# A change to a kernel

A Trainium2 kernel in raw Bass for eight cores. Each change is traced through the code before it is run; then its result is given, and at the end why.

## The inputs

From the reference program:

~~~python
D_MODEL = 1024
BATCH = 32
SEQ = 2048
DEPTH = 1
DEC_BATCH = 32
DEC_SEQ = 16
PAST_LEN = 2048
CHUNK = 64
LRU_WIDTH = D_MODEL // 2
ATTN_WIDTH = D_MODEL - LRU_WIDTH
HEAD_DIM = 64
N_HEADS = ATTN_WIDTH // HEAD_DIM
N_LRU_BLOCKS = 8
LRU_BLOCK = LRU_WIDTH // N_LRU_BLOCKS
CONV_WIDTH = 4
LRU_C = 8.0
LEFT_CHUNKS = 8
BAND = (LEFT_CHUNKS + 1) * CHUNK
MAX_REL = 128
D_FF = ((8 * D_MODEL // 3 + 255) // 256) * 256
IN_COLS = 2 * LRU_WIDTH + 3 * ATTN_WIDTH
EPS = 1e-6
CACHE_ROWS = min(LEFT_CHUNKS * CHUNK, PAST_LEN)
def setup_inputs(seed: int = 0) -> dict:
    key = jax.random.key(seed)
    ks = jax.random.split(key, 24)
    f32 = jnp.float32
    def nrm(k, shape, s):
        return s * jax.random.normal(k, shape, f32)
    u = jax.random.uniform(ks[14], (DEPTH, LRU_WIDTH), f32, 0.9, 0.999)
    s = u ** (1.0 / LRU_C)
    lam = jnp.log(s) - jnp.log1p(-s)
    return {
        'x_prompt': nrm(ks[0], (BATCH, SEQ, D_MODEL), 1.0),
        'x_sample': nrm(ks[1], (DEC_BATCH, DEC_SEQ, D_MODEL), 1.0),
        'state_conv': nrm(ks[2], (DEPTH, DEC_BATCH, CONV_WIDTH - 1, LRU_WIDTH), 1.0),
        'state_lru': nrm(ks[3], (DEPTH, DEC_BATCH, LRU_WIDTH), 0.5),
        'cache_k': nrm(ks[4], (DEPTH, DEC_BATCH, CACHE_ROWS, N_HEADS, HEAD_DIM), 1.0),
        'cache_v': nrm(ks[5], (DEPTH, DEC_BATCH, CACHE_ROWS, N_HEADS, HEAD_DIM), 1.0),
        'norm_mix': 1.0 + nrm(ks[6], (DEPTH, D_MODEL), 0.05),
        'w_in': nrm(ks[7], (DEPTH, D_MODEL, IN_COLS), D_MODEL ** -0.5),
        'conv_w': nrm(ks[8], (DEPTH, CONV_WIDTH, LRU_WIDTH), CONV_WIDTH ** -0.5),
        'conv_b': nrm(ks[9], (DEPTH, LRU_WIDTH), 0.02),
        'lru_wa': nrm(ks[10], (DEPTH, N_LRU_BLOCKS, LRU_BLOCK, LRU_BLOCK), LRU_BLOCK ** -0.5),
        'lru_ba': nrm(ks[11], (DEPTH, LRU_WIDTH), 0.02),
        'lru_wx': nrm(ks[12], (DEPTH, N_LRU_BLOCKS, LRU_BLOCK, LRU_BLOCK), LRU_BLOCK ** -0.5),
        'lru_bx': nrm(ks[13], (DEPTH, LRU_WIDTH), 0.02),
        'lru_lambda': lam,
        'rel_bias': nrm(ks[15], (DEPTH, N_HEADS, 2 * MAX_REL + 1), 0.1),
        'norm_lru_out': 1.0 + nrm(ks[16], (DEPTH, LRU_WIDTH), 0.05),
        'norm_attn_out': 1.0 + nrm(ks[17], (DEPTH, ATTN_WIDTH), 0.05),
        'w_out': nrm(ks[18], (DEPTH, D_MODEL, D_MODEL), D_MODEL ** -0.5),
        'norm_ffn': 1.0 + nrm(ks[19], (DEPTH, D_MODEL), 0.05),
        'w_gate': nrm(ks[20], (DEPTH, D_MODEL, D_FF), D_MODEL ** -0.5),
        'w_up': nrm(ks[21], (DEPTH, D_MODEL, D_FF), D_MODEL ** -0.5),
        'w_down': nrm(ks[22], (DEPTH, D_FF, D_MODEL), D_FF ** -0.5),
        'norm_final': 1.0 + nrm(ks[23], (D_MODEL,), 0.05),
    }
~~~

## The kernel

This version passes the check below. Parts that the changes do not touch are left out, as marked.

~~~python
import numpy as np
from contextlib import ExitStack
import concourse.bass as bass
import concourse.mybir as mybir
from concourse.bass_utils import run_bass_kernel_spmd
F32 = mybir.dt.float32
BF16 = mybir.dt.bfloat16
AF = mybir.ActivationFunctionType
ALU = mybir.AluOpType
D = 1024
LW = 512
DFF = 2816
NF = 22
INC = 2560
EPS = 1e-6
NEG = -30000.0
NCD = dict(allow_slow_non_contiguous=True)
C0 = 0.7978845608028654
C1 = 0.7978845608028654 * 0.044715
B_IN = [0, 1, 2, 3]
B_INV = 4
B_INK = 5
B_OUT = [6, 7]
B_GU = list(range(8, 19))
B_DN = list(range(19, 25))
NBLK = 25
NFW = 5
NMW = 5
NSLOTS = 66
NCAST = 14
SS1, R1, SS2, R2, SS3, R3, SSA, SL0, RL, SCA = (0, 4, 8, 12, 16, 20, 24, 28, 32, 36)
T1C, T2C, T3C, TAC, TLC, RS, SQL = (40, 44, 48, 52, 56, 60, 68)
IN_ORDER = {"p": [0, 1, 4, 5, 2, 3, 6, 7, 8, 9, 10, 11, 12, 13, 14, 15],
            "s": [8, 9, 10, 11, 12, 13, 14, 15, 0, 1, 4, 5, 2, 3, 6, 7]}
def tiles_of(NSEQ, SEQ, NS, DSEQ):
    NT = SEQ // 512
    tiles = []
    for s in range(NSEQ):
        for t in range(NT):
            tiles.append(dict(kind="p", s=s, t=t, nb=4, nr=128, ntok=512, nseg=1, L=512, last=(t == NT - 1),
                              row0=s * SEQ + t * 512, woff=(t % 2) * 512, vblk=[(4 * t + b) % 8 for b in range(4)]))
    tiles.append(dict(kind="s", s=0, t=0, nb=1, nr=NS * DSEQ, ntok=NS * DSEQ, nseg=NS, L=DSEQ, last=True, row0=0,
                      woff=512, vblk=[4]))
    return tiles
def casts_of(late_k):
    gu = [(g, i) for i in range(NF // 2) for g in "gu"]
    order = [("in", i) for i in (0, 2, 1, 3, 4, 5, 6, 7)] + [("v", 0), ("v", 1)] + [("out", i) for i in range(4)]
    ks, dn = [("k", 0), ("k", 1)], [("dn", half, i) for half in range(2) for i in range(6)]
    return order + (gu + dn + ks if late_k else gu[:16] + ks + gu[16:] + dn)
def cast_slots(n):
    at = [(0, -1)] * NCAST + [(0, s) for s in range(15, NSLOTS, 3)]
    return at + [(1, 2 * i) for i in range(n - len(at))]
def units_of(T, NS):
# ... lines 54 to 59 left out
    else:
        for sq in range(NS):
            for hg in range(2):
                out += [(sq, hg, cb, sq == 0 and cb == 0, False) for cb in range(4)]
        out += [(NS, hg, 4, False, True) for hg in range(2)]
    return out
def rounds_of(T, NS):
    us = units_of(T, NS)
    if T["kind"] == "s":
        return [[i, i + 1] for i in range(0, len(us), 2)] + [[]]
    out = []
    for i, (m, hg, kb, fst, lst) in enumerate(us):
        if fst or len(out[-1]) == 3:
            out.append([])
        out[-1].append(i)
    return out + [[]]
def plan_of(T, NS):
    plan = [[] for _ in range(NSLOTS)]
    def put(s, *step):
        plan[s].append(step)
# ... lines 80 to 131 left out
    if prompt:
        for i in range(len(rounds_of(T, NS))):
            first = [step for step in plan[34 + i] if step[0] in ("v", "o")]
            plan[34 + i] = first + [("att", i)] + [step for step in plan[34 + i] if step[0] not in ("v", "o")]
    return plan
def build(NSEQ, SEQ, NS, DSEQ=16):
    nc = bass.Bass("TRN2", target_bir_lowering=False)
    dt = lambda n, s, k="ExternalInput", d=F32: nc.dram_tensor(n, s, d, kind=k).ap()
    xp = dt("x_prompt", [NSEQ * SEQ, D])
    xs = dt("x_sample", [NS * DSEQ, D])
    state_conv = dt("state_conv", [NS, 3, LW])
# ... lines 143 to 163 left out
    O = "ExternalOutput"
# ... lines 165 to 176 left out
    tiles = tiles_of(NSEQ, SEQ, NS, DSEQ)
    J = len(tiles)
    BLK, UN, GRP, KV, LAST = [0], [0], [0], [0], [0]
# ... lines 180 to 185 left out
    GW = [8 * sum(T["last"] * T["nseg"] for T in tiles[:j]) for j in range(J + 1)]
# ... lines 187 to 190 left out
    def chunk(j, s):
        return ("gu"[s % 2], s // 2) if s < 2 * NF else ("d", (s - 2 * NF) // 11, (s - 2 * NF) % 11)
    fturn, mturn, mpos, xturn, fn, mn, mlast = {}, {}, {}, {}, [0] * 4, [0] * 3, 0
    f_loads, m_loads, now = [], [], 0
    def take_f(key, bank):
        fturn[key] = (bank, fn[bank])
        fn[bank] += 1
    def take_m(key, nbank):
        nonlocal mlast
        mlast = (mlast + 1) % nbank
        mturn[key] = (mlast, mn[mlast])
        mpos[key] = now
        mn[mlast] += 1
    xload_at = {}
    for p in range(J + 2):
        for s in range(NSLOTS):
            now += 1
            if p >= 2 and s < tiles[p - 2]["nb"]:
                xturn["n3", p - 2, s] = len(xturn)
            if p < J and 5 <= s < 5 + tiles[p]["nb"]:
                xload_at[p, s - 5] = now
            if 1 <= p <= J:
                j, ck = p - 1, chunk(p - 1, s)
# ... lines 214 to 219 left out
                        for b in range(tiles[j]["nb"]):
# ... lines 221 to 225 left out
            for step in mix(p, s):
# ... lines 227 to 235 left out
                        take_m(("s", p, i), nbank)
                if kind in ("sq1", "sq2"):
                    xturn["t" + kind[2], p, a[0]] = len(xturn)
                if kind == "ckx":
                    xturn["ck", p, a[0], a[1]] = len(xturn)
                if kind == "in" and a[0] % 2 == 0:
                    m_loads.append([(p, "in", a[0] // 2), ("in", p, a[0] + 1)])
                if kind in ("v", "k") and a[0] == 0:
                    for half in range(2):
                        m_loads.append([(p, kind, half), (kind, p, tiles[p]["nb"] - 1)])
                if kind == "o" and a == (0, 0):
                    for half in range(4):
                        m_loads.append([(p, "out", half), ("o", p, tiles[p]["nb"] - 1, 1)])
    xorder = list(xturn)
    casts = casts_of(SEQ >= 1536)
    cast_no = {key: i for i, key in enumerate(casts)}
    cast_at = cast_slots(len(casts))
    castpos = lambda key: NSLOTS * cast_at[cast_no[key]][0] + cast_at[cast_no[key]][1] + 9
    fslot = {l[0]: i for i, l in enumerate(f_loads)}
    mslot = {l[0]: i for i, l in enumerate(m_loads)}
    order = [(max(f_loads[i - NFW][2] if i >= NFW else 0, castpos(f_loads[i][0][1:]) if f_loads[i][0][0] == 0 else 0), 1,
              i, ("f", i)) for i in range(len(f_loads))]
    order += [(mpos[m_loads[i - NMW][1]] if i >= NMW else 0, 0, i, ("m", i)) for i in range(len(m_loads))]
    slot0 = xload_at[J - 1, 0] - 5
    order += [(slot0 + 5, -2, 0, ("state",))]
    for sq in range(NS):
        for half in range(2):
            order += [(slot0 + (28 + 7 * (sq - 1) + half if sq else 10), 2, half, ("ck", sq, half)),
                      (slot0 + (31 + 7 * (sq - 1) + half if sq else 10), 3, half, ("cv", sq, half))]
    order = [o[3] for o in sorted(order, key=lambda o: o[:3])]
    with ExitStack() as es:
        sb = lambda n, s, d=F32: es.enter_context(nc.sbuf_tensor(n, s, d))
        sem = lambda n: es.enter_context(nc.semaphore(n))
        fw = sb("fw", [128, NFW, 2048], BF16)
        mw = sb("mw", [128, NMW, 2048], BF16)
        X = sb("X", [128, 2, 4, D])
        actT = sb("actT", [128, 8, 512], BF16)
        ffnT = sb("ffnT", [128, 8, 512], BF16)
        hT = sb("hT", [128, NF, 512], BF16)
        tmp = sb("tmp", [128, 2, 4, 512])
        upre = sb("upre", [128, 4, 515])
        gbuf = sb("gbuf", [128, 4, 512])
        qT = sb("qT", [128, 8, 512], BF16)
        kT = sb("kT", [128, 4, 1024], BF16)
        vext = sb("vext", [128, 8, 8, 66], BF16)
        ucb = sb("ucb", [128, 2, 512], BF16)
        y2 = sb("y2", [128, 2, 512], BF16)
# ... lines 283 to 290 left out
        gfin = sb("gfin", [128, D])
        gw = sb("gw", [128, 2, 4, 128], BF16)
        ident = sb("ident", [128, 128], BF16)
        turned = sb("turned", [128, 128], BF16)
        ones = sb("ones", [128, 2], BF16)
        cst = sb("cst", [128, 64])
        st = sb("st", [128, 96])
        hprev = sb("hprev", [128, 4, 4])
        tails = sb("tails", [128, 2, 32])
        rowsT = sb("rowsT", [128, 2, 32])
        gains = sb("gains", [128, 3, 8])
        pp = lambda n: es.enter_context(nc.psum_tensor(n, [128, 512], F32))
        psF = [pp("psF%d" % i) for i in range(4)]
        psM = [pp("psM%d" % i) for i in range(3)]
        psO = pp("psO")
        CW = lambda j, c: cst[:, j * 4 + c: j * 4 + c + 1]
        CB = lambda c: cst[:, 16 + c: 17 + c]
        HBA = lambda c: cst[:, 20 + c: 21 + c]
        HBX = lambda c: cst[:, 24 + c: 25 + c]
        C8 = lambda c: cst[:, 28 + c: 29 + c]
        HC8 = lambda c: cst[:, 32 + c: 33 + c]
        EM05 = cst[:, 40:41]
        EP05 = cst[:, 41:42]
        s_x0, s_x = [sem("x0%d" % b) for b in range(4)], [sem("x%d" % b) for b in range(4)]
        s_ext, s_bias, s_gfin, g_mask, d_ident = sem("ext"), sem("bias"), sem("gfin"), sem("g_mask"), sem("d_ident")
        s_cast = [sem("cast%d" % i) for i in range(NCAST)]
        w_in_r = w_in.rearrange("(k p) c -> p k c", p=128)
        w_out_r = w_out.rearrange("(k p) c -> p k c", p=128)
        w_gu_r = {"g": w_gate.rearrange("(k p) c -> p k c", p=128), "u": w_up.rearrange("(k p) c -> p k c", p=128)}
        w_d_r = w_down.rearrange("(k p) c -> p k c", p=128)
        def scratch(key):
            kind, *i = key
            if kind == "dn":
                w = 2048 if i[1] < 5 else 1024
                return wsc[B_DN[i[1]]][:, i[0] * w:(i[0] + 1) * w]
            blk = {"in": B_IN[i[0] // 2 % 4], "v": B_INV, "k": B_INK, "out": B_OUT[i[0] // 2 % 2], "g": B_GU[i[0] % 11],
                   "u": B_GU[i[0] % 11]}[kind]
            h = {"g": 0, "u": 1}.get(kind, i[0] % 2)
            return wsc[blk][:, h * 2048:(h + 1) * 2048]
        def original(key):
            kind, *i = key
            if kind == "dn":
                return w_d_r[:, 4 * i[1]:min(4 * i[1] + 4, NF), i[0] * 512:(i[0] + 1) * 512]
            if kind in "gu":
                return w_gu_r[kind][:, :, i[0] * 256:(i[0] + 1) * 256]
            if kind == "in":
                return w_in_r[:, :, i[0] * 256:(i[0] + 1) * 256]
            if kind == "out":
                return w_out_r[:, 2 * i[0]:2 * i[0] + 2, :]
            c0 = 2048 if kind == "v" else 1536
            return w_in_r[:, 4 * i[0]:4 * i[0] + 4, c0:c0 + 512]
        def cast(g, n):
            if n >= NCAST:
                g.wait_ge(s_cast[n % NCAST], 16 * (n // NCAST))
            w = original(casts[n])
            g.dma_start(out=scratch(casts[n]).rearrange("p (k c) -> p k c", k=w.shape[1]), in_=w).then_inc(s_cast[n % NCAST], 16)
# ... lines 347 to 349 left out
        E8 = scr[0:8, 1, :]
        u_rows, u_misc, u_e8, u_cols, u_cst, u_gains = (sem("u_" + n) for n in ("rows", "misc", "e8", "cols", "cst", "gains"))
        u_clr, u_gst, u_id, u_half, u_lam, u_ext = (sem("u_" + n) for n in ("clr", "gst", "id", "half", "lam", "ext"))
        vectors = [(conv_w.rearrange("j (c p) -> (j c) p", p=128), 0)]
        vectors += [(w.rearrange("(c p) -> c p", p=128), r) for w, r in
                    [(conv_b, 16), (lru_ba, 20), (lru_bx, 24), (lru_lambda, 28),
                     (norm_mix, 32), (norm_ffn, 40), (norm_lru_out, 48), (norm_attn_out, 52)]]
        def setup_sync(sp):
            for w, r in vectors[5:]:
                if r == 32:
                    sp.wait_ge(u_clr, 1)
                sp.dma_start(out=rows[r:r + w.shape[0], :], in_=w).then_inc(u_rows, 16)
            for b in range(4):
                sp.dma_start(out=X[:, 0, b, :], in_=xp[b * 128:(b + 1) * 128, :]).then_inc(s_x0[b], 16)
            sp.wait_ge(u_ext, 2)
            sp.dma_start(out=ext, in_=E8[:, 0:400]).then_inc(s_ext, 16)
        def setup_gpsimd(g):
            for n in range(4):
# ... lines 368 to 428 left out
        block = es.enter_context(nc.Block())
        s_f = [sem("f%d" % i) for i in range(NFW)]
        s_m = [sem("m%d" % i) for i in range(NMW)]
        s_y = [sem("y%d" % b) for b in range(4)]
        s_k, s_v, s_state, s_tail = sem("k"), sem("v"), sem("state"), sem("tail")
        s_ck, s_cv = [sem("ck%d" % h) for h in range(2)], [sem("cv%d" % h) for h in range(2)]
        f_filled = [sem("f_filled%d" % i) for i in range(4)]
        f_taken = [sem("f_taken%d" % i) for i in range(4)]
        m_filled = [sem("m_filled%d" % i) for i in range(3)]
        m_taken = [sem("m_taken%d" % i) for i in range(3)]
        p_pv, p_dn = sem("p_pv"), sem("p_dn")
        a_sq1, a_ucb, a_gsq, a_e1, a_e2, a_tg, a_sqrt, a_sqA, a_sq2, a_tanh, a_sq3, a_cv = (
            sem("a_" + n) for n in ("sq1", "ucb", "gsq", "e1", "e2", "tg", "sqrt", "sqA", "sq2", "tanh", "sq3", "cv"))
        d_xs1, d_cv, d_iu, d_gl, d_b, d_scan, d_yl, d_rc, d_fin, d_ssl, d_yab, d_xs2, d_y, d_ck, d_tail, d_st = (
            sem("d_" + n) for n in ("xs1", "conv", "iu", "gl", "b", "scan", "yl", "rc", "fin", "ssl", "yab", "xs2", "y", "ck", "tail", "st"))
        g_t1, g_r1, g_hist, g_g1, g_g2, g_hp, g_y2, g_rl, g_sql, g_ta, g_sa, g_sca, g_t2, g_r2, g_t3, g_r3, g_z, g_w, g_si, g_yl = (
            sem("g_" + n) for n in ("t1", "r1", "hist", "g1", "g2", "hp", "y2", "rl", "sql", "ta", "sa", "sca", "t2",
                                    "r2", "t3", "r3", "z", "w", "si", "yl"))
        uv = lambda T, c: upre[:, c, 0:T["nseg"] * (3 + T["L"])].rearrange("p (s l) -> p s l", s=T["nseg"])
# ... lines 448 to 451 left out
        V = lambda T, c, k: tmp[:, c % 2, k - 1, 0:T["ntok"]]
        yv = lambda c: gbuf[:, c, :].bitcast(BF16)[:, 0:512]
        def kvst(T, which, b):
            if which == "k":
                return ya[0:T["nr"], b, :]
            return upre[0:T["nr"], b, 3:515] if T["kind"] == "p" else ya[0:T["nr"], 3, :]
# ... lines 458 to 460 left out
        CV = lambda sg: 12 * (sg % 2)
        HV = lambda sg: 24 + 4 * (sg % 2)
        def tail_views(conv, lru, nseg):
            out = []
            for kb in range((nseg + 1) // 2):
                n = min(2, nseg - 2 * kb)
                cr = conv[2 * kb:2 * kb + n].rearrange("s j (c p) -> (s j c) p", p=128)
                hr = lru[2 * kb:2 * kb + n].rearrange("s (c p) -> (s c) p", p=128)
                for g in range(4):
                    out.append((cr[:, 32 * g:32 * g + 32], rowsT[32 * g:32 * g + 12 * n, kb, :]))
                    out.append((hr[:, 32 * g:32 * g + 32], rowsT[32 * g + 24:32 * g + 24 + 4 * n, kb, :]))
            return out
        def wait_filled(e, key):
            e.wait_ge(m_filled[mturn[key][0]], mturn[key][1] + 1)
        def wait_taken(e, key):
            e.wait_ge(m_taken[mturn[key][0]], mturn[key][1] + 1)
        def wait_ffilled(e, key):
            e.wait_ge(f_filled[fturn[key][0]], fturn[key][1] + 1)
        def wait_ftaken(e, key):
            e.wait_ge(f_taken[fturn[key][0]], fturn[key][1] + 1)
        def wait_xsb(e, key):
            i = xturn[key] - 2
            if i >= 0:
                old = xorder[i]
                if old[0] == "n3":
                    e.wait_ge(a_sq3, BLK[old[1]] + old[2] + 1)
                else:
                    wait_filled(e, old)
        @block.tensor
        def _(pe):
            pe.wait_ge(d_ident, 1)
            def free(key):
                if mturn[key][1]:
                    pe.wait_ge(m_taken[mturn[key][0]], mturn[key][1])
                return mturn[key][0]
            def f_free(key):
                if fturn[key][1]:
                    pe.wait_ge(f_taken[fturn[key][0]], fturn[key][1])
                return fturn[key][0]
            def f_loaded(*blk):
                pe.wait_ge(s_f[fslot[blk] % NFW], 16 * (fslot[blk] // NFW + 1))
            def m_loaded(*blk):
                pe.wait_ge(s_m[mslot[blk] % NMW], 16 * (mslot[blk] // NMW + 1))
            def transposes(key, signal, at, nr):
                pe.wait_ge(signal, at)
                t = free(key)
                q = xturn[key] % 2
                for k in range(8):
                    i = pe.transpose(out=bf8(t)[:, k, 0:nr], in_=xsb[0:nr, q, k * 128:(k + 1) * 128],
                                     identity=ident[0:nr, 0:nr])
                i.then_inc(m_filled[t], 1)
            def feed_forward(j, s):
                T = tiles[j]
# ... lines 514 to 527 left out
                else:
# ... lines 529 to 535 left out
                    for b in range(nb):
# ... lines 537 to 542 left out
                        if c == 10:
                            i.then_inc(f_filled[t], 1)
                        elif b == nb - 1 and c % 2:
                            i.then_inc(p_dn, 1)
            def project(p, T, m):
                TS = slice(0, T["ntok"])
                if m == (8 if T["kind"] == "s" else 0):
                    for b in range(T["nb"]):
                        wait_taken(pe, ("t1", p, b))
                if m % 2 == 0:
                    m_loaded(p, "in", m // 2)
                wv = mw[:, mslot[p, "in", m // 2] % NMW, :].rearrange("p (k a c) -> p a k c", k=8, a=2)
                t = free(("in", p, m))
                for k in range(8):
                    i = pe.matmul(psM[t][:, TS], lhsT=wv[:, m % 2, k, :], rhs=actT[:, k, TS], start=(k == 0), stop=(k == 7))
                i.then_inc(m_filled[t], 1)
            def rows(p, T, which, b):
                nr = T["nr"]
                if b == 0:
                    m_loaded(p, which, 0)
                    m_loaded(p, which, 1)
                t = free((which, p, b))
                for k in range(8):
                    wv = mw[:, mslot[p, which, k // 4] % NMW, :].rearrange("p (k c) -> p k c", k=4)
                    i = pe.matmul(psM[t][0:nr, :], lhsT=actT[:, k, b * 128:b * 128 + nr], rhs=wv[:, k % 4, :],
                                  start=(k == 0), stop=(k == 7))
                i.then_inc(m_filled[t], 1)
            def gates(p, T, c):
                TS = slice(0, T["ntok"])
                pe.wait_ge(a_ucb, 4 * p + c + 1)
                for i in range(2):
                    t = free(("ga", p, c, i))
                    pe.matmul(psM[t][:, TS], lhsT=gw[:, i, c, :], rhs=ucb[:, c % 2, TS], start=True,
                              stop=True).then_inc(m_filled[t], 1)
            def squares(p, T, pr):
                nr = T["nr"]
                pe.wait_ge(g_y2, 4 * p + 2 * pr + 2)
                t = free(("ssl", p, pr))
                for b in range(T["nb"]):
                    for q in range(2):
                        i = pe.matmul(psM[t][0:nr, b:b + 1], lhsT=y2[:, q, b * 128:b * 128 + nr], rhs=ones[:, 0:1],
                                      start=(q == 0), stop=(q == 1), skip_group_check=True)
                i.then_inc(m_filled[t], 1)
            def scores(p, T, u):
# ... lines 587 to 599 left out
                for pair in range(2):
                    hp = hg * 2 + pair
                    i = pe.matmul(sv[0:nk, 2 * pair:2 * pair + 2, 0:ncol], lhsT=kT[:, hp, kcol:kcol + nk],
                                  rhs=qT[:, 2 * hp:2 * hp + 2, qs], start=(pair == 0), stop=(bias is None and pair == 1),
                                  skip_group_check=True)
                if bias is not None:
# ... lines 606 to 608 left out
            def values(p, T, u):
# ... lines 610 to 625 left out
                ov = o[:, 0:260].rearrange("p (h d) -> p h d", h=4)
                pu = pT0[:] if T["kind"] == "p" and kb == 0 else pT[:, (UN[p] + u) % 4, :]
                for jj in range(4):
                    i = pe.matmul(ov[0:w, jj, :], lhsT=pu[0:nk, jj * w:(jj + 1) * w],
                                  rhs=vext[0:nk, vb, hg * 4 + jj, 0:65], start=(fst and jj == 0), stop=(lst and jj == 3),
                                  skip_group_check=True)
                i.then_inc(p_pv, 1)
            def attention(p, T, i):
# ... lines 634 to 641 left out
                for u in rounds[p][i]:
                    if T["kind"] == "s" and u % 8 == 0 and u < 8 * NS:
                        for half in range(2):
                            wait_taken(pe, ("ck", p, u // 8, half))
                    scores(p, T, u)
            def y_transposes(p, T, b):
                nr = T["nr"]
                pe.wait_ge(d_yab, BLK[p] + b + 1)
                t = free(("tA", p, b))
                for hp in range(4):
                    i = pe.transpose(out=bf8(t)[:, hp, 0:nr], in_=yab[0:nr, b % 2, hp * 128:(hp + 1) * 128],
                                     identity=ident[0:nr, 0:nr])
                i.then_inc(m_filled[t], 1)
            def out(p, T, b, half):
                nr = T["nr"]
                if b == 0 and half == 0:
                    pe.wait_ge(g_yl, 4 * p + 4)
                    for i in range(4):
# ... lines 660 to 670 left out
            for p in range(J + 1):
                for s in range(NSLOTS):
                    if p:
                        feed_forward(p - 1, s)
                    for kind, *a in mix(p, s):
                        T = tiles[p]
# ... lines 677 to 694 left out
                        elif kind == "t2":
                            transposes(("t2", p, a[0]), d_xs2, BLK[p] + a[0] + 1, T["nr"])
        @block.scalar
        def _(a):
            setup_scalar(a)
            def feed_forward(j, s):
                ck, TS = chunk(j, s), slice(0, tiles[j]["ntok"])
                if ck[0] == "g":
                    f = ck[1]
                    wait_ffilled(a, ("g", j, f))
                    if NF * j + f >= 2:
                        wait_ftaken(a, ("u", j, f - 2) if f >= 2 else ("u", j - 1, NF + f - 2))
                    a.activation(out=scr[:, f % 2, TS], in_=psF[fbank(("g", j, f))][:, TS], func=AF.Tanh,
                                 scale=0.5).then_inc(a_tanh, 1)
            def square3(j, b):
                nr, q = tiles[j]["nr"], xturn["n3", j, b] % 2
                for half in range(2):
                    wait_ftaken(a, ("d", j, half, b))
                wait_xsb(a, ("n3", j, b))
                a.activation(out=xsb[0:nr, q, :], in_=X[0:nr, j % 2, b, :], func=AF.Square,
                             accum_out=st[0:nr, SS3 + b:SS3 + b + 1]).then_inc(a_sq3, 1)
            def square1(p, T, b):
                nr, q = T["nr"], xturn["t1", p, b] % 2
                if p:
                    a.wait_ge(s_x[b], 16 * p)
                else:
                    a.wait_ge(s_x0[b], 16)
                wait_xsb(a, ("t1", p, b))
                a.activation(out=xsb[0:nr, q, :], in_=X[0:nr, p % 2, b, :], func=AF.Square,
                             accum_out=st[0:nr, SS1 + b:SS1 + b + 1]).then_inc(a_sq1, 1)
            def project(p, T, m):
                TS, c, t = slice(0, T["ntok"]), m % 4, bank(("in", p, m))
                wait_filled(a, ("in", p, m))
                if m < 4:
                    if p:
                        a.wait_ge(g_hist, 4 * (p - 1) + c + 1)
                    if LAST[p]:
                        a.wait_ge(s_v, 16 * KV[p])
                    a.activation(out=uv(T, c)[:, :, 3:3 + T["L"]], in_=seg(T, psM[t][:, TS]),
                                 func=AF.Copy).then_inc(m_taken[t], 1)
                elif m < 8:
                    if p:
                        wait_filled(a, ("o", p - 1, tiles[p - 1]["nb"] - 1, 1))
                    a.activation(out=gbuf[:, c, TS], in_=psM[t][:, TS], func=AF.Copy).then_inc(m_taken[t], 1)
                elif m < 12:
                    a.activation(out=qT[0:64, 2 * c, TS], in_=psM[t][0:64, TS], func=AF.Copy)
                    a.activation(out=qT[64:128, 2 * c + 1, TS], in_=psM[t][64:128, TS],
                                 func=AF.Copy).then_inc(m_taken[t], 1)
                else:
                    a.activation(out=kT[:, c, T["woff"]:T["woff"] + T["ntok"]], in_=psM[t][:, TS],
# ... lines 745 to 759 left out
            def conv_copy(p, T, c):
                TS = slice(0, T["ntok"])
                a.wait_ge(d_cv, 16 * p + 4 * c + 4)
                if c >= 2:
                    wait_filled(a, ("ga", p, c - 2, 1))
                a.activation(out=ucb[:, c % 2, TS], in_=V(T, c, 4), func=AF.Copy).then_inc(a_ucb, 1)
            def gelu_square(p, T, c):
                TS = slice(0, T["ntok"])
                wait_taken(a, ("in", p, 4 + c))
                if 4 * p + c - 1 > 0:
                    a.wait_ge(d_b, 4 * p + c - 1)
                a.activation(out=V(T, c, 1), in_=gbuf[:, c, TS], func=AF.Square).then_inc(a_gsq, 1)
            def gelu_tanh(p, T, c):
                a.wait_ge(g_g2, 4 * p + c + 1)
                a.activation(out=V(T, c, 1), in_=V(T, c, 1), func=AF.Tanh).then_inc(a_tg, 1)
            def gates(p, T, c):
                TS = slice(0, T["ntok"])
# ... lines 777 to 790 left out
            def root(p, T, c):
                a.wait_ge(a_e2, 4 * p + c + 1)
                a.activation(out=V(T, c, 1), in_=V(T, c, 1), func=AF.Sqrt, bias=0.25, scale=-0.25).then_inc(a_sqrt, 1)
            def cached_keys(p, sq, half):
                t = bank(("ck", p, sq, half))
                wait_filled(a, ("ck", p, sq, half))
                for cbl in range(2):
                    c0 = (2 * half + cbl) * 128
                    i = a.activation(out=kT[:, :, c0:c0 + 128], in_=bf8(t)[:, cbl * 4:cbl * 4 + 4, :], func=AF.Copy)
                i.then_inc(m_taken[t], 1)
            def cached_values(p, sq, half):
                a.wait_ge(s_cv[half], 16 * (sq + 1))
                a.wait_ge(p_pv, UN[p] + 8 * sq)
                for cb in range(2):
                    a.activation(out=vext[:, 2 * half + cb, :, 0:64],
                                 in_=cstV(half)[:, cb, :].rearrange("p (h d) -> p h d", h=8), func=AF.Copy).then_inc(a_cv, 1)
# ... lines 807 to 831 left out
            def square_y(p, T, b):
                nr = T["nr"]
                a.wait_ge(d_fin, GRP[p] + 2 * b + 2)
                if BLK[p] + b >= 1:
                    a.wait_ge(a_sqA, BLK[p] + b)
                a.activation(out=yab[0:nr, b % 2, :], in_=ya[0:nr, b, :], func=AF.Square,
                             accum_out=st[0:nr, SSA + b:SSA + b + 1]).then_inc(a_sqA, 1)
            def square2(p, T, b):
                nr, q = T["nr"], xturn["t2", p, b] % 2
                for half in range(2):
                    wait_taken(a, ("o", p, b, half))
                wait_xsb(a, ("t2", p, b))
                a.activation(out=xsb[0:nr, q, :], in_=X[0:nr, p % 2, b, :], func=AF.Square,
                             accum_out=st[0:nr, SS2 + b:SS2 + b + 1]).then_inc(a_sq2, 1)
            for p in range(J + 2):
                for s in range(NSLOTS):
                    if p >= 2 and s < tiles[p - 2]["nb"]:
                        square3(p - 2, s)
                    if 1 <= p <= J:
                        feed_forward(p - 1, s)
                    for kind, *x in mix(p, s):
                        T = tiles[p]
# ... lines 854 to 881 left out
        def _(v):
            setup_vector(v)
            def feed_forward(j, s):
                T, ck, TS = tiles[j], chunk(j, s), slice(0, tiles[j]["ntok"])
                nb, nr = T["nb"], T["nr"]
                if ck[0] == "u":
# ... lines 888 to 894 left out
                    v.scalar_tensor_tensor(out=hT[:, f, TS], in0=s0, scalar=0.5, in1=psF[tu][:, TS], op0=ALU.mult,
                                           op1=ALU.mult).then_inc(f_taken[tu], 1)
                elif ck[0] == "d" and ck[2] == 10:
                    half = ck[1]
                    for b in range(nb):
# ... lines 900 to 903 left out
            def final(j, b):
                nr = tiles[j]["nr"]
                v.wait_ge(s_gfin, 16)
                v.wait_ge(g_r3, BLK[j] + b + 1)
                v.scalar_tensor_tensor(out=X[0:nr, j % 2, b, :], in0=X[0:nr, j % 2, b, :], scalar=st[0:nr, R3 + b:R3 + b + 1],
                                       in1=gfin[0:nr, :], op0=ALU.mult, op1=ALU.mult).then_inc(d_y, 1)
            def scale(key, rcol, ready, at, done, par, nr, b):
                v.wait_ge(ready, at)
                v.tensor_scalar(out=xsb[0:nr, xturn[key] % 2, :], in0=X[0:nr, par, b, :],
                                scalar1=st[0:nr, rcol + b:rcol + b + 1], scalar2=None, op0=ALU.mult).then_inc(done, 1)
            def gained(key, dst, gain, nr, b):
                t = bank(key)
                wait_filled(v, key)
                n = gain.shape[1]
                v.tensor_tensor(out=dst[:, :, b * 128:b * 128 + nr], in0=bf8(t)[:, 0:n, 0:nr],
                                in1=gain.unsqueeze(2).to_broadcast([128, n, nr]),
                                op=ALU.mult).then_inc(m_taken[t], 1)
            def conv(p, T, c):
                L = T["L"]
# ... lines 923 to 936 left out
            def gelu(p, T, c):
                TS = slice(0, T["ntok"])
                v.wait_ge(a_tg, 4 * p + c + 1)
                v.scalar_tensor_tensor(out=gbuf[:, c, TS], in0=V(T, c, 1), scalar=1.0, in1=gbuf[:, c, TS], op0=ALU.add,
                                       op1=ALU.mult).then_inc(d_gl, 1)
            def gate(p, T, c):
                wait_taken(v, ("ga", p, c, 1))
                v.wait_ge(d_cv, 16 * p + 4 * c + 4)
                v.scalar_tensor_tensor(out=V(T, c, 2), in0=V(T, c, 2), scalar=1.0, in1=V(T, c, 4), op0=ALU.add,
                                       op1=ALU.mult).then_inc(d_iu, 1)
            def scan(p, T, c):
                TS = slice(0, T["ntok"])
# ... lines 949 to 963 left out
            def tail(p, T):
                v.wait_ge(g_w, GW[p + 1])
                if LAST[p]:
                    v.wait_ge(s_tail, 16 * 8 * LAST[p])
                v.transpose(out=rowsT[:], in_=tails[:]).then_inc(d_tail, 1)
            def state():
                v.wait_ge(s_state, 16 * 8 * ((NS + 1) // 2))
                v.transpose(out=tails[:], in_=rowsT[:]).then_inc(d_st, 1)
            def sum_squares(p, T, pr):
                nb, nr, t = T["nb"], T["nr"], bank(("ssl", p, pr))
                wait_filled(v, ("ssl", p, pr))
                if pr == 0:
                    v.tensor_scalar(out=st[0:nr, SL0:SL0 + nb], in0=psM[t][0:nr, 0:nb], scalar1=1.0 / LW, scalar2=EPS,
                                    op0=ALU.mult, op1=ALU.add).then_inc(m_taken[t], 1)
                else:
                    wait_taken(v, ("ssl", p, 0))
                    v.scalar_tensor_tensor(out=st[0:nr, TLC:TLC + nb], in0=psM[t][0:nr, 0:nb], scalar=1.0 / LW,
                                           in1=st[0:nr, SL0:SL0 + nb], op0=ALU.mult, op1=ALU.add).then_inc(m_taken[t], 1)
# ... lines 982 to 997 left out
            def scale_y(p, T, b):
                nr = T["nr"]
                v.wait_ge(g_sca, BLK[p] + b + 1)
                if b >= 2:
                    wait_filled(v, ("tA", p, b - 2))
                v.tensor_scalar(out=yab[0:nr, b % 2, :], in0=ya[0:nr, b, :], scalar1=st[0:nr, SCA + b:SCA + b + 1],
                                scalar2=None, op0=ALU.mult).then_inc(d_yab, 1)
            def residual(p, T, b, half):
                nr, t = T["nr"], bank(("o", p, b, half))
                xh = X[0:nr, p % 2, b, half * 512:(half + 1) * 512]
                wait_filled(v, ("o", p, b, half))
                v.scalar_tensor_tensor(out=xh, in0=psM[t][0:nr, :], scalar=st[0:nr, RL + b:RL + b + 1], in1=xh,
                                       op0=ALU.mult, op1=ALU.add).then_inc(m_taken[t], 1)
            def cached_keys(p, sq, half):
                q = xturn["ck", p, sq, half] % 2
                v.wait_ge(s_ck[half], 16 * (sq + 1))
                wait_xsb(v, ("ck", p, sq, half))
                v.tensor_copy(out=xsb[:, q, :].rearrange("p (cb f) -> p cb f", cb=2), in_=cstK(half)).then_inc(d_ck, 1)
            for p in range(J + 2):
                for s in range(NSLOTS):
# ... lines 1018 to 1020 left out
                    if 1 <= p <= J:
                        feed_forward(p - 1, s)
                    if p >= 2 and 1 <= s <= tiles[p - 2]["nb"]:
                        final(p - 2, s - 1)
                    for kind, *x in mix(p, s):
                        T = tiles[p]
# ... lines 1027 to 1038 left out
                        elif kind == "ssl":
                            sum_squares(p, T, x[0])
                        elif kind == "tail" and T["last"]:
                            tail(p, T)
                        elif kind == "state":
                            state()
                        elif kind == "ckx":
                            cached_keys(p, x[0], x[1])
                        elif kind == "att" and x[0]:
                            for u in rounds[p][x[0] - 1]:
                                finish(p, T, u)
# ... lines 1050 to 1054 left out
                            residual(p, T, x[0], x[1])
                        elif kind == "xs2":
                            scale(("t2", p, x[0]), R2, g_r2, BLK[p] + x[0] + 1, d_xs2, p % 2, T["nr"], x[0])
                        elif kind == "t2":
                            if p and x[0] == 0:
                                wait_ffilled(v, ("u", p - 1, NF - 1))
                            gained(("t2", p, x[0]), ffnT, gains[:, 1, :], T["nr"], x[0])
        @block.gpsimd
        def _(g):
            setup_gpsimd(g)
            def rsqrt(nr, ss, tc, rc, ready, at, mid, done):
                g.wait_ge(ready, at)
                g.tensor_scalar(out=st[0:nr, tc:tc + 1], in0=st[0:nr, ss:ss + 1], scalar1=1.0 / D, scalar2=EPS, op0=ALU.mult,
                                op1=ALU.add).then_inc(mid, 1)
                g.wait_ge(mid, at)
                g.tensor_tensor(out=st[0:nr, rc:rc + 1], in0=st[0:nr, tc:tc + 1], in1=EM05[0:nr, :], op=ALU.pow).then_inc(done, 1)
            def store(j, b):
                T = tiles[j]
                nr, r0 = T["nr"], T["row0"] + b * 128
                g.wait_ge(d_y, BLK[j] + b + 1)
                g.dma_start(out=(y_prompt if T["kind"] == "p" else y_sample)[r0:r0 + nr, :],
                            in_=X[0:nr, j % 2, b, :]).then_inc(s_y[b], 16)
            def load_x(p, T, b):
                if p >= 2:
                    g.wait_ge(s_y[b], 16 * (p - 1))
                r0 = T["row0"] + b * 128
                g.dma_start(out=X[0:T["nr"], p % 2, b, :], in_=(xp if T["kind"] == "p" else xs)[r0:r0 + T["nr"], :]
                            ).then_inc(s_x[b], 16)
            def history(p, T, c):
                if T["last"]:
                    wait_taken(g, ("in", p, c))
                    if c == 0 and LAST[p]:
                        g.wait_ge(d_tail, LAST[p])
                    if T["kind"] == "s":
                        g.wait_ge(g_si, 3 * ((NS + 1) // 2))
                    for sg in range(T["nseg"]):
                        g.tensor_copy(out=tails[:, sg // 2, CV(sg):CV(sg) + 12].rearrange("p (j c) -> p j c", c=4)[:, :, c],
                                      in_=uv(T, c)[:, sg, T["L"]:T["L"] + 3]).then_inc(g_w, 1)
                if T["kind"] == "p":
                    g.wait_ge(d_cv, 16 * p + 4 * c + 4)
                    if T["last"]:
                        g.memset(upre[:, c, 0:3], 0.0).then_inc(g_hist, 1)
                    else:
                        g.tensor_copy(out=upre[:, c, 0:3], in_=upre[:, c, 512:515]).then_inc(g_hist, 1)
            def rows(p, T, which, b):
                if T["last"]:
                    wait_taken(g, (which, p, b))
                    if T["kind"] == "p":
                        dst = (prompt_v if which == "v" else prompt_k)[T["s"]][b * 128:(b + 1) * 128, :]
                    else:
                        dst = (sample_v if which == "v" else sample_k)[:, :]
                    g.dma_start(out=dst, in_=kvst(T, which, b)).then_inc(s_k if which == "k" else s_v, 16)
            def gelu_poly(p, T, c):
                V1 = V(T, c, 1)
                g.wait_ge(a_gsq, 4 * p + c + 1)
                g.tensor_scalar(out=V1, in0=V1, scalar1=C1, scalar2=C0, op0=ALU.mult, op1=ALU.add).then_inc(g_g1, 1)
                g.wait_ge(g_g1, 4 * p + c + 1)
                g.tensor_tensor(out=V1, in0=V1, in1=gbuf[:, c, 0:T["ntok"]], op=ALU.mult).then_inc(g_g2, 1)
# ... lines 1113 to 1132 left out
            def lru_scale(p, T):
                nb, nr = T["nb"], T["nr"]
                wait_taken(g, ("ssl", p, 1))
                g.tensor_tensor(out=st[0:nr, RL:RL + nb], in0=st[0:nr, TLC:TLC + nb],
                                in1=EM05[0:nr, :].to_broadcast([nr, nb]), op=ALU.pow).then_inc(g_rl, 1)
                g.tensor_tensor(out=st[0:nr, SQL:SQL + nb], in0=st[0:nr, TLC:TLC + nb],
                                in1=EP05[0:nr, :].to_broadcast([nr, nb]), op=ALU.pow).then_inc(g_sql, 1)
            def attention_scale(p, T, b):
                nr, n = T["nr"], BLK[p] + b + 1
                g.wait_ge(a_sqA, n)
                g.tensor_scalar(out=st[0:nr, TAC + b:TAC + b + 1], in0=st[0:nr, SSA + b:SSA + b + 1], scalar1=1.0 / LW,
                                scalar2=EPS, op0=ALU.mult, op1=ALU.add).then_inc(g_ta, 1)
                g.wait_ge(g_ta, n)
                g.tensor_tensor(out=st[0:nr, SCA + b:SCA + b + 1], in0=st[0:nr, TAC + b:TAC + b + 1], in1=EM05[0:nr, :],
                                op=ALU.pow).then_inc(g_sa, 1)
                g.wait_ge(g_sa, n)
                g.wait_ge(g_sql, p + 1)
                g.tensor_tensor(out=st[0:nr, SCA + b:SCA + b + 1], in0=st[0:nr, SCA + b:SCA + b + 1],
                                in1=st[0:nr, SQL + b:SQL + b + 1], op=ALU.mult).then_inc(g_sca, 1)
            def tail(p, T):
                g.wait_ge(d_tail, LAST[p] + 1)
                conv, lru = (prompt_conv, prompt_lru) if T["kind"] == "p" else (sample_conv, sample_lru)
                s0 = T["s"] if T["kind"] == "p" else 0
                for dst, src in tail_views(conv[s0:s0 + T["nseg"]], lru[s0:s0 + T["nseg"]], T["nseg"]):
                    g.dma_start(out=dst, in_=src).then_inc(s_tail, 16)
            def state(p):
                g.wait_ge(d_st, 1)
                g.wait_ge(g_hist, 4 * p)
                g.wait_ge(g_hp, 4 * p)
                g.wait_ge(s_v, 16 * KV[p])
                for kb in range((NS + 1) // 2):
                    for s2 in range(2):
                        sg = 2 * kb + s2
                        g.tensor_copy(out=upre[:, :, sg * 19:sg * 19 + 3],
                                      in_=tails[:, kb, CV(sg):CV(sg) + 12].rearrange("p (j c) -> p c j", c=4)).then_inc(g_si, 1)
                    g.tensor_copy(out=hprev[:, :, 2 * kb:2 * kb + 2],
                                  in_=tails[:, kb, 24:32].rearrange("p (s c) -> p c s", s=2)).then_inc(g_si, 1)
            def clear(p, u):
                U = UN[p] + u
                g.wait_ge(p_pv, U - 3)
                g.memset(pT[:, U % 4, 0:256], 0.0).then_inc(g_z, 1)
            def bias_tables():
                g.wait_ge(s_ext, 16)
                for i, base in enumerate([129, 1]):
                    g.dma_start(out=biasT[:, i, :, :],
                                in_=bass.AP(tensor=ext.tensor, offset=base, ap=[[1, 128], [400, 8], [1, 128]])).then_inc(s_bias, 16)
                for s in range(4):
                    g.dma_start(out=biasN[16 * s:16 * s + 16, :, 48 - 16 * s:64 - 16 * s],
                                in_=bass.AP(tensor=ext.tensor, offset=113, ap=[[1, 16], [400, 8], [1, 16]])).then_inc(s_bias, 16)
            for p in range(J + 2):
                for s in range(NSLOTS):
                    if (p, s) == (0, 14):
                        bias_tables()
                    if (p, s) == (0, 33):
                        g.wait_ge(s_bias, 16 * 6)
                        g.memset(biasT[0:64, 1, :, 0:64], NEG).then_inc(g_mask, 1)
                    if (p, s) in cast_at:
                        cast(g, cast_at.index((p, s)))
                    if p >= 2 and s < tiles[p - 2]["nb"]:
                        n = BLK[p - 2] + s + 1
                        rsqrt(tiles[p - 2]["nr"], SS3 + s, T3C + s, R3 + s, a_sq3, n, g_t3, g_r3)
                    if p >= 2 and 1 <= s <= tiles[p - 2]["nb"]:
                        store(p - 2, s - 1)
                    if 1 <= p < J and 5 <= s < 5 + tiles[p]["nb"]:
                        load_x(p, tiles[p], s - 5)
                    for kind, *x in mix(p, s):
                        T = tiles[p]
                        if kind == "sq1":
                            rsqrt(T["nr"], SS1 + x[0], T1C + x[0], R1 + x[0], a_sq1, BLK[p] + x[0] + 1, g_t1, g_r1)
                        elif kind == "conv":
                            history(p, T, x[0])
                        elif kind in ("v", "k"):
                            rows(p, T, kind, x[0])
                        elif kind == "gelA":
                            gelu_poly(p, T, x[0])
                        elif kind == "scan":
                            after_scan(p, T, x[0])
                        elif kind == "rl":
                            lru_scale(p, T)
                        elif kind == "att" and T["kind"] == "s":
                            for u in rounds[p][x[0]]:
                                if units[p][u][0] < NS:
                                    clear(p, u)
                        elif kind == "tail" and T["last"]:
                            tail(p, T)
                        elif kind == "state":
                            state(p)
# ... lines 1220 to 1223 left out
            for b in range(4):
                g.wait_ge(s_y[b], 16 * (J if b == 0 else J - 1))
            g.wait_ge(s_tail, 16 * 8 * (LAST[J - 1] + (NS + 1) // 2))
            g.wait_ge(s_k, 16 * KV[J])
            g.wait_ge(s_v, 16 * KV[J])
        @block.sync
        def _(sp):
            setup_sync(sp)
            for what, *x in order:
                if what == "f":
                    (j, kind, *at), _, _ = f_loads[x[0]]
                    if x[0] >= NFW:
                        last = f_loads[x[0] - NFW][1]
                        if isinstance(last, int):
                            sp.wait_ge(p_dn, last)
                        else:
                            wait_ffilled(sp, last)
                    w = scratch((kind, *at))
                    if j == 0:
                        sp.wait_ge(s_cast[cast_no[kind, *at] % NCAST], 16 * (cast_no[kind, *at] // NCAST + 1))
                    sp.dma_start(out=fw[:, x[0] % NFW, 0:w.shape[1]], in_=w).then_inc(s_f[x[0] % NFW], 16)
                elif what == "m":
                    (p, kind, i), _ = m_loads[x[0]]
                    if x[0] >= NMW:
                        wait_filled(sp, m_loads[x[0] - NMW][1])
                    if p == min(q for q in range(J) if (q, kind, i) in mslot):
                        sp.wait_ge(s_cast[cast_no[kind, i] % NCAST], 16 * (cast_no[kind, i] // NCAST + 1))
                    sp.dma_start(out=mw[:, x[0] % NMW, :], in_=scratch((kind, i))).then_inc(s_m[x[0] % NMW], 16)
                elif what == "state":
                    sp.wait_ge(s_tail, 16 * 8 * LAST[J - 1])
                    sp.wait_ge(d_tail, LAST[J - 1])
                    for src, dst in tail_views(state_conv, state_lru, NS):
                        sp.dma_start(out=dst, in_=src).then_inc(s_state, 16)
                elif what == "ck":
                    sq, half = x
                    if sq:
                        sp.wait_ge(d_ck, 2 * (sq - 1) + half + 1)
                    elif J >= 3:
                        sp.wait_ge(s_y[1 + half], 16 * (J - 2))
                    sp.dma_start(out=cstK(half), in_=cache_k[sq][half * 256:(half + 1) * 256, :].rearrange("(c p) f -> p c f", p=128)
                                 ).then_inc(s_ck[half], 16)
                elif what == "cv":
                    sq, half = x
                    if sq:
                        sp.wait_ge(a_cv, 4 * (sq - 1) + 2 * half + 2)
                    elif half == 0 and J >= 3:
                        sp.wait_ge(s_y[3], 16 * (J - 2))
                    elif half == 1:
                        sp.wait_ge(d_yab, BLK[J - 1])
                    sp.dma_start(out=cstV(half), in_=cache_v[sq][half * 256:(half + 1) * 256, :].rearrange("(c p) f -> p c f", p=128)
                                 ).then_inc(s_cv[half], 16)
    return nc
_CACHE = {}
def kernel(**inputs):
    NC = 8
    B, SEQ, _ = inputs["x_prompt"].shape
    DB, DSEQ, _ = inputs["x_sample"].shape
    NSEQ = B // NC
    NS = DB // NC
# ... lines 1283 to 1303 left out
    R = res.results
# ... lines 1305 to 1317 left out
~~~

## The check

Each version is built for the chip and then run in the instruction-level simulator with its race detector on. The run must end, and the outputs must be finite and agree with the reference within bounds. A version can fail by a data race, a semaphore race, a deadlock, NaN or inf, wrong values, a read of memory that it has not written, or a refusal by the build. The simulator fills memory that was never written with NaN and refuses most reads of bytes that still belong to an earlier tile.

## Change 1, to the kernel above

~~~diff
--- before.py
+++ after.py
@@ -256,6 +256,7 @@
     order = [(max(f_loads[i - NFW][2] if i >= NFW else 0, castpos(f_loads[i][0][1:]) if f_loads[i][0][0] == 0 else 0), 1,
               i, ("f", i)) for i in range(len(f_loads))]
     order += [(mpos[m_loads[i - NMW][1]] if i >= NMW else 0, 0, i, ("m", i)) for i in range(len(m_loads))]
+    order += [(0, -1, b, ("x", b)) for b in range(tiles[1]["nb"])]
     slot0 = xload_at[J - 1, 0] - 5
     order += [(slot0 + 5, -2, 0, ("state",))]
     for sq in range(NS):
@@ -715,10 +716,10 @@
                              accum_out=st[0:nr, SS3 + b:SS3 + b + 1]).then_inc(a_sq3, 1)
             def square1(p, T, b):
                 nr, q = T["nr"], xturn["t1", p, b] % 2
-                if p:
-                    a.wait_ge(s_x[b], 16 * p)
+                if p >= 2:
+                    a.wait_ge(s_x[b], 16 * (p - 1))
                 else:
-                    a.wait_ge(s_x0[b], 16)
+                    a.wait_ge(s_x0[b], 16 * (p + 1))
                 wait_xsb(a, ("t1", p, b))
                 a.activation(out=xsb[0:nr, q, :], in_=X[0:nr, p % 2, b, :], func=AF.Square,
                              accum_out=st[0:nr, SS1 + b:SS1 + b + 1]).then_inc(a_sq1, 1)
@@ -1075,8 +1076,7 @@
                 g.dma_start(out=(y_prompt if T["kind"] == "p" else y_sample)[r0:r0 + nr, :],
                             in_=X[0:nr, j % 2, b, :]).then_inc(s_y[b], 16)
             def load_x(p, T, b):
-                if p >= 2:
-                    g.wait_ge(s_y[b], 16 * (p - 1))
+                g.wait_ge(s_y[b], 16 * (p - 1))
                 r0 = T["row0"] + b * 128
                 g.dma_start(out=X[0:T["nr"], p % 2, b, :], in_=(xp if T["kind"] == "p" else xs)[r0:r0 + T["nr"], :]
                             ).then_inc(s_x[b], 16)
@@ -1193,7 +1193,7 @@
                         rsqrt(tiles[p - 2]["nr"], SS3 + s, T3C + s, R3 + s, a_sq3, n, g_t3, g_r3)
                     if p >= 2 and 1 <= s <= tiles[p - 2]["nb"]:
                         store(p - 2, s - 1)
-                    if 1 <= p < J and 5 <= s < 5 + tiles[p]["nb"]:
+                    if 2 <= p < J and 5 <= s < 5 + tiles[p]["nb"]:
                         load_x(p, tiles[p], s - 5)
                     for kind, *x in mix(p, s):
                         T = tiles[p]
@@ -1249,6 +1249,9 @@
                     if p == min(q for q in range(J) if (q, kind, i) in mslot):
                         sp.wait_ge(s_cast[cast_no[kind, i] % NCAST], 16 * (cast_no[kind, i] // NCAST + 1))
                     sp.dma_start(out=mw[:, x[0] % NMW, :], in_=scratch((kind, i))).then_inc(s_m[x[0] % NMW], 16)
+                elif what == "x":
+                    b, r0 = x[0], tiles[1]["row0"] + x[0] * 128
+                    sp.dma_start(out=X[:, 1, b, :], in_=xp[r0:r0 + 128, :]).then_inc(s_x0[b], 16)
                 elif what == "state":
                     sp.wait_ge(s_tail, 16 * 8 * LAST[J - 1])
                     sp.wait_ge(d_tail, LAST[J - 1])
~~~

### Trace

1. The hunks in order.
 - `order`: four or fewer entries `(0, -1, b, ("x", b))`, one per block of `tiles[1]`, on the sync queue.
 - `square1`: for p >= 2 the wait becomes `s_x[b]` at 16*(p-1); for p = 0 and 1 it becomes `s_x0[b]` at 16*(p+1).
 - `load_x`: the `if p >= 2` guard is dropped and the wait always stands.
 - gpsimd loop: `load_x` runs only for `2 <= p < J`.
 - sync loop: a branch "x" starts a DMA into `X[:, 1, b, :]` that adds 16 to `s_x0[b]`.
 Buffers touched are X half 1 and X's readers; semaphores are `s_x0[0..3]` and `s_x[0..3]`. No PSUM bank and no shape changes.

2. Place in the sync stream. The key of "x" is (0, -1, b). The first five m loads have (0, 0, i), and f loads of tile 0 have a cast position of at least 8 (66*0 + (-1) + 9). State, ck and cv keys start from `slot0`, which is `xload_at[J-1, 0] - 5`, far later. The four x entries therefore sort first, b = 0, 1, 2, 3, directly after `setup_sync`. The sort uses `o[:3]`, so the mixed tuples in the fourth place are never compared.

3. Shapes and addresses. With 32 sequences over 8 cores NSEQ = 4, and SEQ = 2048 gives NT = 4, so J = 17. `tiles[1]` is kind "p", s = 0, t = 1, nb = 4, row0 = 512. The source rows are 512..639, 640..767, 768..895, 896..1023 of `xp`, each [128, 1024] F32. The destination `X[:, 1, b, :]` is [128, 1024] F32. This is a plain copy without cast or transpose, which the Trainium skill's DMA page assigns to SP without objection. Shape and dtype are legal.

4. Counts on `s_x`. Loads now exist for p = 2..16. For p = 2, `load_x` is the first increment of `s_x[b]`, and `square1` waits 16*(2-1) = 16. For p = 8 it is the seventh, and the wait is 112. For p = 16 (sample tile, nb = 1) it is the fifteenth on `s_x[0]`, and the wait is 240. These agree. Can two of these loads be in flight at once on one `s_x[b]`? Load p waits `s_y[b]` at 16*(p-1), meaning stores 0..p-2 are complete. The store of tile p-2 follows `d_y`, which follows `g_r3`, `a_sq3` and the residual path of that tile, and so its `square1`. Load p = 3 thus waits for the store of tile 1, though load p = 2 may still be unconsumed. Is that a hazard? In the gpsimd program, load 3 comes in period 3, after the `rsqrt` of `sq1` for p = 2 in period 2, which waits `a_sq1` at BLK[2]+b+1; that increment comes from the square that waited for load 2. So load 3 is ordered behind the wait on load 2, and this semaphore is clean.

5. The removed guard in `load_x`. It is never called with p = 1 now, and for p >= 2 the wait is unchanged. The bytes of X half 0 for p = 2 are protected by `s_y[b]` >= 16 and those of half 1 for p = 3 by 32. Nothing altered here.

6. Counts on `s_x0`. `setup_sync` has `sp.dma_start(out=X[:, 0, b, :], ...).then_inc(s_x0[b], 16)`; the new branch adds a second 16 for the same b. Scalar waits 16 for p = 0 and 32 for p = 1. The final value 32 is reached, so neither wait blocks for ever. For p = 1 the sum of both DMAs is required, so 32 means both have landed.

7. The p = 0 wait asks for 16 while two DMAs add to the same semaphore. Is the second DMA issued only after that wait has passed? Between the two on the sync queue stand only `sp.wait_ge(u_ext, 2)` and the `ext` store. Neither is a wait on `s_x0[b]` or on `a_sq1`. `u_ext` is incremented in setup code that is left out; its name and its use order E8 before the store of `ext`. The printed scalar program calls `setup_scalar(a)` before its loop, and `square1(0, b)` sits in that loop, after setup. No printed line makes sync wait for `square1(0, b)`, and sync goes from the `ext` store straight to the x DMAs.

8. Does the sync queue itself order the pair? The Trainium skill's DMA page says it does not: each of up to 16 engines posts its own +1, completion is not FIFO per issuing engine, and two DMAs in flight on one semaphore can let the lower threshold pass before the first has landed. Here k = 16 for both (128 partitions). Example for b = 3: 12 engines finish tile 0's block, and four of them finish tile 1's block before the last four engines finish tile 0's. `s_x0[3]` reads 12 + 4 = 16. `square1(0, 3)` then reads `X[:, 0, 3, :]` with four engines' partitions not yet written. So the wait for 16 can be met by different sets of increments.

9. Comparison with other semaphores with several increments, to see whether the kernel relies on such sharing. `s_cast[n % NCAST]` is reused only after `g.wait_ge(s_cast[n % NCAST], 16 * (n // NCAST))`. Fills of `s_m` slots are issued after `wait_filled` of the matmul that waited on the previous fill. `s_bias` and the `s_tail` of a tile are waited at full totals. The one partial threshold with an unordered successor is the new one on `s_x0`.

10. Other consequences. X half 1 is written earlier than before, in setup. Do any setup buffers live there? The definitions at lines 283 to 290 and 347 to 349 and the setup functions are left out, so that cannot be settled; the verdict does not need it. Readers of X half 1 for tile 1 follow `a_sq1`, which follows the 32 wait, and the next writer (load 3) follows `s_y`. Deadlock: the x DMAs have no wait of their own and only delay later sync work by their issue time.

11. Weighing. Sorting, counts, shapes and the `s_x` chain hold. The fault is the wait at 16 on `s_x0[b]` for p = 0, with tile 1's DMA of the same semaphore issued without any order against that wait. It exists on the printed order whatever the timing, and a race detector should report it on the semaphore before values matter; in the simulated timing the values might well be right. The data-race reading of `X[:, 0, b, :]` is the same fault seen from the memory. The only route to a pass would be a hidden wait behind `u_ext` that orders `square1(0, b)` before sync's x DMAs, which the order of setup and loop on scalar speaks against. The forecast is a semaphore race on `s_x0`.

Verdict before the run: it fails with a semaphore race (chance of passing: 7 in 100).

### Result

The version failed with a semaphore race.

~~~text
SemaphoreRace: Activation (I-23263) waits for semaphore $100 x00 >= 16, which can be met by SP (I-38008) (incremented it to 16) and also by SP (I-38014) (incremented it to 32): on hardware the wait may pass after either.
~~~

## Trying a fix

Steps 7 and 8 found this: Activation I-23263 waits for `x00` >= 16 in `square1(0, 0)`, while SP I-38008 adds tile 0's 16 and SP I-38014 tile 1's. A repair can separate these counts; a semaphore of tile 1's own does so without holding the early load.

~~~diff
--- before.py
+++ after.py
@@ -314,4 +314,5 @@
         EP05 = cst[:, 41:42]
         s_x0, s_x = [sem("x0%d" % b) for b in range(4)], [sem("x%d" % b) for b in range(4)]
+        s_x1 = [sem("x1%d" % b) for b in range(4)]
         s_ext, s_bias, s_gfin, g_mask, d_ident = sem("ext"), sem("bias"), sem("gfin"), sem("g_mask"), sem("d_ident")
         s_cast = [sem("cast%d" % i) for i in range(NCAST)]
@@ -720,5 +721,5 @@
                     a.wait_ge(s_x[b], 16 * (p - 1))
                 else:
-                    a.wait_ge(s_x0[b], 16 * (p + 1))
+                    a.wait_ge((s_x1 if p else s_x0)[b], 16)
                 wait_xsb(a, ("t1", p, b))
                 a.activation(out=xsb[0:nr, q, :], in_=X[0:nr, p % 2, b, :], func=AF.Square,
@@ -1252,5 +1253,5 @@
                 elif what == "x":
                     b, r0 = x[0], tiles[1]["row0"] + x[0] * 128
-                    sp.dma_start(out=X[:, 1, b, :], in_=xp[r0:r0 + 128, :]).then_inc(s_x0[b], 16)
+                    sp.dma_start(out=X[:, 1, b, :], in_=xp[r0:r0 + 128, :]).then_inc(s_x1[b], 16)
                 elif what == "state":
                     sp.wait_ge(s_tail, 16 * 8 * LAST[J - 1])
~~~

Each `s_x0[b]` and `s_x1[b]` now gains 16 once and is waited for at 16, so no other load can meet either wait. `s_x[b]` keeps its chain from tile 2 on. Four more semaphores are needed, and the printed ones leave room. The larger risk is left-out setup code that may stage data in X half 1, which sync now writes early; that would show as a data race hidden by the first fault. Chance of passing: 80 in 100.

The patched version passed the check.

In the run with `s_x1` neither semaphore is reported. The patch leaves the sort key of the loads alone, so they still sit at the head of sync's order; the patched version was not run on a chip. The patch cures the fault, adds no wait and gives up no part of the change, at the price of four semaphores. The forecast's worry about staging in X half 1 was a guess at left-out setup lines; no data race appeared. The three hunks were tested only together.

## Why change 1 failed

The deciding rule is in the Trainium skill's page "DMA: Bandwidth & Descriptors": each engine posts its own +1, so two DMAs in flight on one semaphore can fill the lower threshold before the first has landed. Before the change tile 1's load added to `s_x[b]`, apart from `s_x0[b]`, and each later `load_x` on gpsimd came after `rsqrt`'s wait on `a_sq1` for the previous tile.

On a chip, `square1(0, b)` could read partitions of `X[:, 0, b, :]` that have not landed. The DMA page reports such stale reads measured on trn2; this version was not run there.

The trace in hindsight. The forecast was right; steps 7 and 8 decided it. Step 7's "stand only" is inexact: loads of the other blocks also stand between the two, but none of them waits. Step 9 did not survey every shared semaphore: `s_ck[half]` and `s_cv[half]` are waited at 16 * (sq + 1), and `d_ck` and `a_cv` order their next loads. No printed line contradicts its conclusion. Steps 7, 10 and 11 met left-out setup lines; the failing run settles that no hidden wait orders the first load's wait before the second load. Step 11's "only route to a pass" is too narrow: a hidden wait that held sync's second load until the first had landed would have served as well, and the failing run rules that out too. Step 10 is wrong to call load 3 the next writer of X half 1: `residual` writes tile 1's block in place before that, and `final` does too, both on the vector engine after `square1(1, b)`. On step 10's question about buffers in X half 1, the patched version passed with the same early writes.

To carry over. When a second DMA is put on a semaphore that already serves an earlier one, check that something orders its issue after the wait on the lower threshold, or after all the increments that this wait counts; queue order on SP does neither.
